# Feed-forward block re-cut into four column chunks, with the remaining gate and up columns moved to the seven-product scheme and pool depths adjusted

A Trainium2 kernel in Tile, reviewed for correctness before it was run.

## The reference

~~~python
import jax, jax.numpy as jnp
from jax import lax
import numpy as np
D_MODEL = 1024
BATCH = 1
SEQ = 512
DEPTH = 2
N_MIXERS = 2
N_POOL_LAYERS = (DEPTH + 1) // 2
N_MLA_LAYERS = DEPTH // 2
POOL_WINDOWS = (2, 4, 8, 16)
N_POOL_GROUPS = len(POOL_WINDOWS)
POOL_GROUP = D_MODEL // N_POOL_GROUPS
N_HEADS = D_MODEL // 128
QK_NOPE = 128
QK_ROPE = 64
QK_HEAD = QK_NOPE + QK_ROPE
V_HEAD = 128
Q_LORA = 3 * D_MODEL // 4
KV_LORA = D_MODEL // 4
ROPE_THETA = 10000.0
Q_BLOCK = 128
D_FF = 2816
FFN_HALF = 0.5
EPS = 1e-6
kernel_name = "hybrid_pool_mla_macaron_trunk"
def rmsnorm(x, gain):
    x32 = x.astype(jnp.float32)
    y = x32 * lax.rsqrt(jnp.mean(x32 * x32, axis=-1, keepdims=True) + EPS)
    return (y * gain.astype(jnp.float32)).astype(x.dtype)
def swiglu(h, w_gate, w_up, w_down):
    return (jax.nn.silu(h @ w_gate) * (h @ w_up)) @ w_down
def pool_mixer(h, w, scale):
    B, S, D = h.shape
    u = h.astype(jnp.float32).reshape(B, S, N_POOL_GROUPS, POOL_GROUP)
    cs = jnp.pad(jnp.cumsum(u, axis=1), ((0, 0), (1, 0), (0, 0), (0, 0)))
    sums = []
    for g, w_len in enumerate(POOL_WINDOWS):
        c = cs[:, :, g]
        lower = jnp.pad(c[:, :S + 1 - w_len], ((0, 0), (w_len - 1, 0), (0, 0)))
        sums.append(c[:, 1:] - lower)
    window_sum = jnp.stack(sums, axis=2)
    t = jnp.arange(S)
    count = jnp.minimum(t[:, None] + 1, jnp.array(POOL_WINDOWS, jnp.int32)[None, :])
    pooled = window_sum / count.astype(jnp.float32)[None, :, :, None] - u
    y = jnp.einsum('bsgc,gcd->bsgd', pooled.astype(h.dtype), w).reshape(B, S, D)
    return y * scale
def rope_tail(x, cos, sin):
    x_nope, x_pe = jnp.split(x, [QK_NOPE], axis=-1)
    x1, x2 = jnp.split(x_pe, 2, axis=-1)
    c = cos[:, :, None, :].astype(x.dtype)
    s = sin[:, :, None, :].astype(x.dtype)
    return jnp.concatenate([x_nope, x1 * c - x2 * s, x2 * c + x1 * s], axis=-1)
def causal_attention(q, k, v):
    B, S, H, Dq = q.shape
    nb = S // Q_BLOCK
    qb = q.reshape(B, nb, Q_BLOCK, H, Dq).transpose(1, 0, 3, 2, 4)
    kt = k.transpose(0, 2, 1, 3)
    vt = v.transpose(0, 2, 1, 3)
    kpos = jnp.arange(S)
    scale = QK_HEAD ** -0.5
    def one_block(args):
        q_blk, blk = args
        s = jnp.einsum('bhqd,bhkd->bhqk', q_blk, kt,
                       preferred_element_type=jnp.float32) * scale
        qpos = blk * Q_BLOCK + jnp.arange(Q_BLOCK)
        s = jnp.where(kpos[None, :] <= qpos[:, None], s, -jnp.inf)
        p = jax.nn.softmax(s, axis=-1).astype(vt.dtype)
        return jnp.einsum('bhqk,bhkv->bhqv', p, vt)
    out = lax.map(one_block, (qb, jnp.arange(nb)))
    return out.transpose(1, 0, 3, 2, 4).reshape(B, S, H, V_HEAD)
def mla_mixer(h, cos, sin, w_in, q_norm, w_q_up, kv_norm, w_kv_up,
              q_head_norm, k_head_norm, w_out):
    B, S, _ = h.shape
    lat = h @ w_in
    cq, ckv, k_pe = jnp.split(lat, [Q_LORA, Q_LORA + KV_LORA], axis=-1)
    q = (rmsnorm(cq, q_norm) @ w_q_up).reshape(B, S, N_HEADS, QK_HEAD)
    kv = (rmsnorm(ckv, kv_norm) @ w_kv_up).reshape(B, S, N_HEADS, QK_NOPE + V_HEAD)
    k_nope, v = jnp.split(kv, [QK_NOPE], axis=-1)
    k = jnp.concatenate(
        [k_nope, jnp.broadcast_to(k_pe[:, :, None, :], (B, S, N_HEADS, QK_ROPE))], axis=-1)
    q = rope_tail(rmsnorm(q, q_head_norm), cos, sin)
    k = rope_tail(rmsnorm(k, k_head_norm), cos, sin)
    o = causal_attention(q, k, v)
    return o.reshape(B, S, N_HEADS * V_HEAD) @ w_out
def setup_inputs(seed: int = 0) -> dict:
    key = jax.random.key(seed)
    ks = jax.random.split(key, 24)
    f32 = jnp.float32
    def dense(k, shape, fan_in):
        return jax.random.normal(k, shape, f32) * fan_in ** -0.5
    def gain(k, shape):
        return 1.0 + 0.05 * jax.random.normal(k, shape, f32)
    x = jax.random.normal(ks[0], (BATCH, SEQ, D_MODEL), f32)
    offsets = jax.random.randint(ks[1], (BATCH, 1), 0, 4096, dtype=jnp.int32)
    positions = (jnp.arange(SEQ, dtype=jnp.int32)[None, :] + offsets).astype(jnp.int32)
    return {
        "x": x,
        "positions": positions,
        "ffn1_norm": gain(ks[2], (DEPTH, D_MODEL)),
        "ffn1_w_gate": dense(ks[3], (DEPTH, D_MODEL, D_FF), D_MODEL),
        "ffn1_w_up": dense(ks[4], (DEPTH, D_MODEL, D_FF), D_MODEL),
        "ffn1_w_down": dense(ks[5], (DEPTH, D_FF, D_MODEL), D_FF),
        "mix_norm": gain(ks[6], (DEPTH, D_MODEL)),
        "pool_w": dense(ks[7], (N_POOL_LAYERS, N_POOL_GROUPS, POOL_GROUP, POOL_GROUP), POOL_GROUP),
        "pool_scale": gain(ks[8], (N_POOL_LAYERS, D_MODEL)),
        "mla_w_in": dense(ks[9], (N_MLA_LAYERS, D_MODEL, Q_LORA + KV_LORA + QK_ROPE), D_MODEL),
        "mla_q_norm": gain(ks[10], (N_MLA_LAYERS, Q_LORA)),
        "mla_w_q_up": dense(ks[11], (N_MLA_LAYERS, Q_LORA, N_HEADS * QK_HEAD), Q_LORA),
        "mla_kv_norm": gain(ks[12], (N_MLA_LAYERS, KV_LORA)),
        "mla_w_kv_up": dense(ks[13], (N_MLA_LAYERS, KV_LORA, N_HEADS * (QK_NOPE + V_HEAD)), KV_LORA),
        "mla_q_head_norm": gain(ks[14], (N_MLA_LAYERS, QK_HEAD)),
        "mla_k_head_norm": gain(ks[15], (N_MLA_LAYERS, QK_HEAD)),
        "mla_w_out": dense(ks[16], (N_MLA_LAYERS, N_HEADS * V_HEAD, D_MODEL), N_HEADS * V_HEAD),
        "ffn2_norm": gain(ks[17], (DEPTH, D_MODEL)),
        "ffn2_w_gate": dense(ks[18], (DEPTH, D_MODEL, D_FF), D_MODEL),
        "ffn2_w_up": dense(ks[19], (DEPTH, D_MODEL, D_FF), D_MODEL),
        "ffn2_w_down": dense(ks[20], (DEPTH, D_FF, D_MODEL), D_FF),
    }
def reference(x, positions, ffn1_norm, ffn1_w_gate, ffn1_w_up, ffn1_w_down, mix_norm,
              pool_w, pool_scale, mla_w_in, mla_q_norm, mla_w_q_up, mla_kv_norm,
              mla_w_kv_up, mla_q_head_norm, mla_k_head_norm, mla_w_out,
              ffn2_norm, ffn2_w_gate, ffn2_w_up, ffn2_w_down):
    inv_freq = 1.0 / (ROPE_THETA ** (jnp.arange(0, QK_ROPE, 2, dtype=jnp.float32) / QK_ROPE))
    ang = positions.astype(jnp.float32)[..., None] * inv_freq
    cos, sin = jnp.cos(ang), jnp.sin(ang)
    for i in range(DEPTH):
        h = rmsnorm(x, ffn1_norm[i])
        x = x + FFN_HALF * swiglu(h, ffn1_w_gate[i], ffn1_w_up[i], ffn1_w_down[i])
        h = rmsnorm(x, mix_norm[i])
        j = i // N_MIXERS
        if i % N_MIXERS == 0:
            x = x + pool_mixer(h, pool_w[j], pool_scale[j])
        else:
            x = x + mla_mixer(h, cos, sin, mla_w_in[j], mla_q_norm[j], mla_w_q_up[j],
                              mla_kv_norm[j], mla_w_kv_up[j], mla_q_head_norm[j],
                              mla_k_head_norm[j], mla_w_out[j])
        h = rmsnorm(x, ffn2_norm[i])
        x = x + FFN_HALF * swiglu(h, ffn2_w_gate[i], ffn2_w_up[i], ffn2_w_down[i])
    return x
_drawn_inputs = setup_inputs
def setup_inputs(seed=0):
    import zlib
    import numpy as np
    out = dict(_drawn_inputs(seed))
    spreads = {}
    factors = {'mla_q_norm': 8.0, 'mla_kv_norm': 7.697, 'mla_q_head_norm': 8.0, 'mla_k_head_norm': 8.0}
    for name, (base, spread) in spreads.items():
        noise = np.random.default_rng([zlib.crc32(name.encode()), seed]).standard_normal(out[name].shape)
        drawn = base * np.exp(spread * noise) if base else spread * noise
        out[name] = __import__('jax').numpy.asarray(drawn.astype(out[name].dtype))
    for name, factor in factors.items():
        out[name] = (out[name] * factor).astype(out[name].dtype)
    return out
~~~

## The kernel before

This version passed the check below.

Parts that the change does not touch are left out, as marked.

~~~python
from contextlib import ExitStack
import numpy as np
import concourse.bass as bass
import concourse.tile as tile
from concourse import mybir
from concourse._compat import with_exitstack
F32 = mybir.dt.float32
F32R = mybir.dt.float32r
I32 = mybir.dt.int32
BF16 = mybir.dt.bfloat16
AF = mybir.ActivationFunctionType
ALU = mybir.AluOpType
AX = mybir.AxisListType
PSUM = bass.MemoryType.PSUM
P = 128
D = 1024
S = 512
FF = 2816
KD = D // P
NT = S // P
NFT = FF // P
THIRDS = ((0, 8), (8, 16), (16, 22))
WINDOWS = (2, 4, 8, 16)
H = 8
DN, DR = 128, 64
QL, KVL = 768, 256
KQ, KKV = QL // P, KVL // P
EPS = 1e-6
WC = 1024
BW = P + 16
NEG = -1.0e30
MAGIC = 12582912.0
TWO_PI = 2.0 * np.pi
G_FFN1, G_MIX, G_FFN2 = 0, 16, 32
G_PS, G_Q, G_KV, G_QN, G_KN = 48, 56, 62, 64, 65
NG = 66
INV_FREQ_BITS = np.array(
    [
        0x3F800000, 0x3F3FF911, 0x3F0FF59A, 0x3ED7E89B, 0x3EA1E89B, 0x3E72D423, 0x3E361887, 0x3E088D77,
        0x3DCCCCCD, 0x3D99940D, 0x3D6655C2, 0x3D2CBA15, 0x3D0186E3, 0x3CC2434F, 0x3C91AD39, 0x3C5A7BF2,
        0x3C23D70A, 0x3BF5B9B0, 0x3BB8449C, 0x3B8A2E77, 0x3B4F3E38, 0x3B1B690D, 0x3AE91528, 0x3AAEC98E,
        0x3A83126F, 0x3A44948C, 0x3A136A16, 0x39DD1725, 0x39A5CB60, 0x3978A815, 0x393A7753, 0x390BD472,
    ],
# ... lines 44 to 48 left out
def _pieces(v, bits):
    out = []
    for n in bits:
        p = _bits(v, n)
        out.append(p)
        v -= p
    out.append(float(np.float32(v)))
    return out
def _wrapped(v):
    pi2 = np.longdouble("6.283185307179586476925286766559005768")
    v = np.longdouble(v)
    return float(v - np.rint(v / pi2) * pi2)
@with_exitstack
def trunk(ctx: ExitStack, tc: tile.TileContext, a: dict, out: bass.AP):
    nc = tc.nc
    cp = ctx.enter_context(tc.tile_pool(name="cp", bufs=1))
    xp = ctx.enter_context(tc.tile_pool(name="xp", bufs=1))
    sp = ctx.enter_context(tc.tile_pool(name="sp", bufs=39))
    wp = ctx.enter_context(tc.tile_pool(name="wp", bufs=3))
    kp = ctx.enter_context(tc.tile_pool(name="kp", bufs=2))
    tp = ctx.enter_context(tc.tile_pool(name="tp", bufs=2))
    pa = ctx.enter_context(tc.tile_pool(name="pa", bufs=6, space=PSUM))
    pb = ctx.enter_context(tc.tile_pool(name="pb", bufs=2, space=PSUM))
    def acc():
        return pa.tile([P, S], F32, tag="acc", name="acc")
    def aux():
        return pb.tile([P, S], F32, tag="aux", name="aux")
    def slot(shape=None):
        return sp.tile(shape or [P, S], F32R, tag="slot", name="slot")
    def work(shape=None):
        return kp.tile(shape or [P, S], F32, tag="work", name="work", bufs=6)
    def small(n, dt=F32, tag=None, bufs=3):
        return tp.tile([P, n], dt, tag=tag or f"sm{n}", name="small", bufs=bufs)
    def mm(ps, lhsT, rhs, start, stop, skip=False):
        nc.tensor.matmul(ps, lhsT, rhs, start=start, stop=stop, skip_group_check=skip)
    def mm3(ps, w, x, first, last):
        mm(ps, w[0], x[0], first, False)
        mm(ps, w[0], x[1], False, False)
        mm(ps, w[1], x[0], False, last)
    def split(src, hi, lo, scale=None):
        if scale is None:
            nc.scalar.activation(hi, src, AF.Copy)
            nc.vector.tensor_tensor(out=lo, in0=src, in1=hi.bitcast(F32), op=ALU.subtract)
        else:
            nc.scalar.activation(hi, src, AF.Copy, scale=scale)
            nc.vector.scalar_tensor_tensor(
                out=lo, in0=src, scalar=scale, in1=hi.bitcast(F32), op0=ALU.mult, op1=ALU.subtract
            )
    def load_w(src, cols):
        raw = wp.tile([P, WC], F32, tag="raw", name="raw")
        hi = wp.tile([P, WC], F32R, tag="whi", name="whi")
        lo = wp.tile([P, WC], F32R, tag="wlo", name="wlo")
# ... lines 101 to 103 left out
    gains = cp.tile([P, NG], F32, name="gains")
    nc.scalar.dma_start(gains, a["gains"])
    xs = [xp.tile([P, S], F32, tag=f"x{j}", name=f"x{j}") for j in range(KD)]
    ident = cp.tile([P, P], F32, name="ident")
    ones = cp.tile([P, P], F32, name="ones")
    nc.vector.memset(ones, 1.0)
    nc.scalar.activation(small(1, tag="mx", bufs=6), ones[:, 0:1], AF.Copy)
    def rsqrt(v, n, out=None):
        i = small(n, I32, tag=f"rsi{n}")
# ... lines 113 to 116 left out
        )
        for last in (False, False, True):
            t = small(n, tag=f"rst{n}")
            nc.vector.tensor_mul(t, y, y)
            nc.vector.scalar_tensor_tensor(
                out=t, in0=t, scalar=-0.5, in1=v, op0=ALU.mult, op1=ALU.mult
            )
            y2 = out if last and out is not None else small(n, tag=f"rsy{n}")
            nc.vector.scalar_tensor_tensor(
                out=y2, in0=t, scalar=1.5, in1=y, op0=ALU.add, op1=ALU.mult
# ... lines 127 to 129 left out
    class Prep:
        def __init__(self, gcol, adder=None):
            self.gcol, self.halves, self.sq = gcol, [], None
            self.adder = adder or nc.vector
        def halve(self, j):
            hi, lo = slot(), slot()
            split(xs[j], hi, lo, gains[:, self.gcol + j : self.gcol + j + 1])
            self.halves.append((hi, lo))
        def square(self, j):
            if self.sq is None:
                self.sq = kp.tile([P, S], F32, tag="sqacc", name="sqacc", bufs=1)
                nc.scalar.activation(self.sq, xs[j], AF.Square)
            else:
                q = work()
                nc.scalar.activation(q, xs[j], AF.Square)
                self.adder.tensor_tensor(out=self.sq, in0=self.sq, in1=q, op=ALU.add)
        def add(self, j):
            steps = (self.square, self.halve) if j >= KD - 1 else (self.halve, self.square)
            for step in steps:
                step(j)
        def rstd(self):
# ... lines 151 to 155 left out
            return rsqrt(v, NT, tp.tile([P, NT], F32, tag="rstd", name="rstd", bufs=2))
        def rstd_rows(self, r):
            ps = aux()
            for i in range(NT):
                dg = tp.tile([P, P], F32, tag="diag", name="diag", bufs=2)
                nc.vector.tensor_scalar(dg, ident, r[:, i : i + 1], None, op0=ALU.mult)
                mm(ps[:, i * P : (i + 1) * P], ones, dg, True, True)
            rows = kp.tile([P, S], F32, tag="rows", name="rows", bufs=2)
            nc.scalar.activation(rows, ps, AF.Copy)
            return rows
    def opening(wg, wu, prep):
        half = WC // 2
        ws = []
        for _ in range(2):
            ws.append([
                wp.tile([P, WC], dt, tag=t, name=t)
                for t, dt in (("raw", F32), ("whi", F32R), ("wlo", F32R))
            ])
        def load_half(e):
            for w, (raw, _, _) in zip((wg, wu), ws):
                nc.sync.dma_start(
                    raw[:, e * half : (e + 1) * half], w[:, e * half : (e + 1) * half]
                )
        def split_half(e):
            hs = slice(e * half, (e + 1) * half)
            for raw, hi, lo in ws:
                split(raw[:, hs], hi[:, hs], lo[:, hs])
        def load_x(j):
            nc.sync.dma_start(xs[j], a["xT"][j])
# ... lines 185 to 188 left out
        load_half(1)
        for j in range(4, KD):
            load_x(j)
        nc.sync.dma_start(ident, a["ident"])
        ps = [acc(), acc()]
        for k in range(KD):
            prep.halve(k)
            if k % 4 == 0:
                split_half(k // 4)
            ks = slice(k * P, (k + 1) * P)
            for p, (_, hi, lo) in zip(ps, ws):
                mm3(p, (hi[:, ks], lo[:, ks]), prep.halves[k], k == 0, k == KD - 1)
        for k in (*range(1, KD), 0):
            prep.square(k)
        return ps
    def ffn(n, layer, prep, nxt, first=False, final=False):
        wg, wu, wd = (a[f"ffn{n}_{k}"] for k in ("gate", "up", "down"))
        with tc.tile_pool(name="fp", bufs=1) as fp:
            ffn_in(fp, wg[layer], wu[layer], wd[layer], prep, nxt, first, final)
    def ffn_in(fp, wg, wu, wd, prep, nxt, first, final):
        xh = prep.halves
        C = S // 2
        KH = KD // 2
        rows = None
        def product(w, x, turned=False, then=None):
            hi, lo = load_w(w, WC)
            p = acc()
            for i in range(KD):
                if then and i == KD - 4:
                    then()
                k = i % 2 * KH + i // 2 if turned else i
                ks = slice(k * P, (k + 1) * P)
                mm3(p, (hi[:, ks], lo[:, ks]), x[k], i == 0, i == KD - 1)
            return p
        def scaled(p):
            z = work()
            nc.vector.tensor_mul(z, p, rows)
            return z
        lower, upper = slice(0, C), slice(C, S)
        def gated(zg, zu):
            z = zg[-1][1]
            for cs, g in zg:
                nc.scalar.activation(z[:, cs], g[:, cs] if g is z else g, AF.Silu)
            return halved(z, zu)
        def halved(z, zu):
            nc.vector.tensor_mul(z, z, zu)
            h = slot(), slot()
            split(z, *h)
            return h
        xn, ts, kept = [None] * KD, {}, []
        def extra():
            return fp.tile([P, S], F32R, tag="t", name="t", bufs=10)
        def normed(k):
            tag, dt = (("s", F32), ("s", F32), ("chi", F32R), ("clo", F32R))[k]
            both = fp.tile([P, 2 * S], dt, tag=tag, name=tag, bufs=2)
            both = both.bitcast(F32) if dt is F32R else both
            kept.append(both)
            for e, j in enumerate((k, KH + k)):
                t = both[:, e * S : (e + 1) * S]
                nc.vector.scalar_tensor_tensor(
                    out=t, in0=xs[j], scalar=gains[:, prep.gcol + j : prep.gcol + j + 1],
                    in1=rows, op0=ALU.mult, op1=ALU.mult,
                )
                xn[j] = (extra(), extra()) if j == KD - 1 else (slot(), slot())
                split(t, *xn[j])
        def x_sums(k):
            b12, b11, b22, b21 = (kept[k][:, c * C : (c + 1) * C] for c in range(4))
            t = [work(), work()]
            t1, t2, t3, t4 = (x[:, c * C : (c + 1) * C] for x in t for c in range(2))
            for out, x, y in ((t1, b12, b11), (t2, b22, t1), (t3, b22, b12), (t4, b21, t2)):
                nc.vector.tensor_tensor(out=out, in0=x, in1=y, op=ALU.subtract)
            for e in range(2):
                new = extra if k < 2 else slot
                hi, lo = new(), new()
                split(t[e], hi, lo)
                ts[k, 2 * e] = hi[:, :C], lo[:, :C]
                ts[k, 2 * e + 1] = hi[:, C:], lo[:, C:]
        def w_sums(top, low):
            hw = WC // 2
            rt = wp.tile([P, WC], F32, tag="raw", name="raw")
            rl = wp.tile([P, WC], F32, tag="raw", name="raw")
            nc.sync.dma_start(rt, top)
            nc.sync.dma_start(rl, low)
            a11, a12, a21, a22 = rt[:, :hw], rt[:, hw:], rl[:, :hw], rl[:, hw:]
            s12 = fp.tile([P, WC], F32, tag="s", name="s", bufs=2)
            s34 = fp.tile([P, WC], F32, tag="s", name="s", bufs=2)
            s1, s2, s3, s4 = s12[:, :hw], s12[:, hw:], s34[:, :hw], s34[:, hw:]
            for out, x, y, op in (
                (s1, a21, a22, ALU.add), (s2, s1, a11, ALU.subtract),
                (s3, a11, a21, ALU.subtract), (s4, a12, s2, ALU.subtract),
            ):
                nc.vector.tensor_tensor(out=out, in0=x, in1=y, op=op)
            def halves(pool, src, n, tag, bufs=None):
                hi = pool.tile([P, n], F32R, tag=tag + "hi", name="hi", bufs=bufs)
                lo = pool.tile([P, n], F32R, tag=tag + "lo", name="lo", bufs=bufs)
                split(src, hi, lo)
                return [(hi[:, c : c + hw], lo[:, c : c + hw]) for c in range(0, n, hw)]
            a11, a12 = halves(wp, rt, WC, "w")
            s1, s2 = halves(wp, s12, WC, "w")
            s3, s4 = halves(fp, s34, WC, "c", 2)
            (a22,) = halves(fp, a22, hw, "d", 1)
            return a11, a12, a22, s1, s2, s3, s4
        class Two:
            def __init__(self, w, f):
                self.w = w[f], w[f + 1]
            def load(self):
                a11, a12, a22, s1, s2, s3, s4 = w_sums(*self.w)
                self.r, self.q = acc()[:, :C], acc()
                self.z = fp.tile([P, 2 * S], F32, tag="z", name="z", bufs=3)
                self.kept = fp.tile([P, 3 * C], F32, tag="m", name="m", bufs=2)
                r, q = self.r, self.q
                ql, qu = q[:, :C], q[:, C:]
                self.products = {
                    1: (r, a11, half(0, 1), True, False), 6: (r, s2, summed(1), False, False),
                    5: (r, s1, summed(0), False, False), 3: (r, s4, half(1, 0), False, True),
                    7: (qu, s3, summed(2), True, False), 2: (ql, a12, half(1, 1), False, False),
                    4: (qu, a22, summed(3), False, True),
                }
            def product(self, n):
                block(*self.products[n])
                c = [slice(e * C, (e + 1) * C) for e in range(4)]
                if n in (1, 6, 7):
                    part = self.r if n != 7 else self.q[:, C:]
                    nc.scalar.activation(self.kept[:, c[(1, 6, 7).index(n)]], part, AF.Copy)
                elif n == 5:
                    plus(self.z[:, c[2]], self.r, self.kept[:, c[2]])
                elif n == 4:
                    z = self.z.rearrange("p (e b t) -> p e b t", e=2, b=2)[:, :, 1]
                    two = "p (e t) -> p e t"
                    plus(
                        z, self.q.rearrange(two, e=2), self.kept[:, : 2 * C].rearrange(two, e=2)
                    )
        def twos(todo):
            last = None
            for two in (*todo, None):
                if two:
                    two.load()
                if not last or not two:
                    one = last or two
                    for n in (5, 4, 3) if last else (1, 7, 6, 2):
                        one.product(n)
                else:
                    for one, n in (
                        (last, 5), (two, 1), (last, 4), (two, 7), (two, 6), (last, 3), (two, 2)
                    ):
                        one.product(n)
                if last:
                    yield last
                last = two
        def silu(two):
            nc.scalar.activation(two.z[:, :C], two.r, AF.Silu)
            nc.scalar.activation(two.z[:, C:], two.z[:, C:], AF.Silu)
            return two.z
        def times(z, two):
            for cs, u in ((slice(0, C), two.r), (slice(C, 2 * S), two.z[:, C:])):
                nc.vector.tensor_mul(z[:, cs], z[:, cs], u)
            for e in range(2):
                h = slot(), slot()
                split(z[:, e * S : (e + 1) * S], *h)
                hs.append(h)
        def plus(out, x, y):
            nc.vector.tensor_tensor(out=out, in0=x, in1=y, op=ALU.add)
        def half(i, j):
            return lambda k: [t[:, j * C : (j + 1) * C] for t in xn[i * KH + k]]
        def summed(i):
            return lambda k: ts[k, i]
        def block(p, w, xk, first, last):
            for k in range(KH):
                ks = slice(k * P, (k + 1) * P)
                for e, (i, j) in enumerate(((0, 0), (0, 1), (1, 0))):
                    mm(
                        p, w[i][:, ks], xk(k)[j], first and k == 0 and e == 0,
                        last and k == KH - 1 and e == 2, skip=True,
                    )
        for f0, f1 in THIRDS:
            hs = []
            for f in range(f0, min(f1, 4), 2):
                if first and f == 0:
                    pg, pu = opening(wg[0], wu[0], prep)
                else:
                    pg = product(wg[f], xh)
                    if f == 2:
                        normed(0)
                    pu = product(wu[f], xh)
                    if f == 2:
                        normed(1)
                if rows is None:
                    r = prep.rstd()
                qg = product(wg[f + 1], xh)
                if rows is None:
                    rows = prep.rstd_rows(r)
                zs = scaled(pg), scaled(pu)
                if f == 2:
                    normed(2)
                hs.append(gated([(slice(0, S), zs[0])], zs[1]))
                qu = product(wu[f + 1], xh)
                zs = scaled(qg), scaled(qu)
                if f == 2:
                    normed(3)
                hs.append(gated([(slice(0, S), zs[0])], zs[1]))
            if f0 == 0:
                us, zu = [], None
                for e in range(4, 8):
                    u = product(wu[e], xn, e == 4)
                    if e < 6:
                        zu = zu if zu is not None else fp.tile([P, 2 * S], F32, tag="z", name="z", bufs=3)
                        z = zu[:, (e - 4) * S : (e - 3) * S]
                        nc.scalar.activation(z, u, AF.Copy)
                        u = z
                    us.append(u)
                    x_sums(e - 4)
                for e, gate in enumerate(twos([Two(wg, 4), Two(wg, 6)])):
                    z = silu(gate)
                    for i, u in enumerate(us[2 * e : 2 * e + 2]):
                        hs.append(halved(z[:, i * S : (i + 1) * S], u))
            else:
                z = None
                for e, two in enumerate(twos([Two(w, f) for f in range(f0, f1, 2) for w in (wg, wu)])):
                    if e % 2 == 0:
                        z = silu(two)
                    else:
                        times(z, two)
            nf = f1 - f0
            for m in range(KD):
                hi, lo = load_w(wd[m][:, f0 * P : f1 * P], nf * P)
                nc_ = 2 if final and f1 == NFT and m == KD - 1 else 1
                for e in range(nc_):
                    p = acc()
                    cs = slice(e * S // nc_, (e + 1) * S // nc_)
                    for f in range(nf):
                        fs = slice(f * P, (f + 1) * P)
                        h = hs[f][0][:, cs], hs[f][1][:, cs]
                        mm3(p[:, cs], (hi[:, fs], lo[:, fs]), h, f == 0, f == nf - 1)
                    nc.vector.scalar_tensor_tensor(
                        out=xs[m][:, cs], in0=p[:, cs], scalar=0.5, in1=xs[m][:, cs],
                        op0=ALU.mult, op1=ALU.add,
                    )
                    if final and f1 == NFT:
                        nc.sync.dma_start(out[m][:, cs], xs[m][:, cs])
                if f1 == NFT and not final:
                    nxt.add(m)
    def pool_layer(prep, nxt):
        with tc.tile_pool(name="pp", bufs=1) as pp:
            braw = pp.tile([P, 2, 4, BW], F32, name="braw")
            nc.scalar.dma_start(braw, a["band"])
            band = pp.tile([P, 2, 4, 3 * P], F32R, name="band")
            nc.gpsimd.memset(band.rearrange("p v g t -> p (v g t)").bitcast(F32), 0.0)
            nc.scalar.activation(band[:, :, :, P : P + BW], braw, AF.Copy)
            corr = pp.tile([P, 4, 16], F32, name="corr")
            nc.scalar.dma_start(corr, a["corr"])
            psc = pp.tile([P, KD], F32, name="psc")
            for g in range(4):
# ... lines 441 to 443 left out
                )
            xh = prep.halves
            ws, zs, uh = {}, {}, {}
            def maps(q, i):
                if q not in ws:
                    ws[q] = load_w(a["pool_w"][q], WC)
                whi, wlo = ws[q]
                ts = slice(i * P, (i + 1) * P)
                zs[q, i] = p = acc()
                for e in range(2):
                    g = 2 * q + e
                    for k in range(2):
                        w = slice((2 * e + k) * 256, (2 * e + k + 1) * 256)
                        x = xh[2 * g + k]
                        mm3(
                            p[:, e * 256 : (e + 1) * 256],
                            (x[0][:, ts], x[1][:, ts]), (whi[:, w], wlo[:, w]),
                            k == 0, k == 1,
                        )
            def halve(q, i):
                uh[q, i] = hi, lo = slot(), slot()
                split(zs[q, i], hi, lo, rstd[:, i : i + 1])
            def pools(q, m):
                g = 2 * q + m // 2
                ms = slice(m * P, (m + 1) * P)
                p = acc()
                for i in range(NT):
                    at = min(i, 2) * P
                    b = P if i < NT - 1 else 0
                    for e in range(2):
                        mm(
                            p[:, at : at + 2 * P], uh[q, i][e][:, ms],
                            band[:, min(i, 1), g, b : b + 2 * P], i == 0 and e == 0,
                            i == NT - 1 and e == 1, skip=True,
                        )
                m += 4 * q
# ... lines 480 to 505 left out
    def rope_tables():
        n = NT * 32
        with tc.tile_pool(name="rp", bufs=1) as rp:
            def tmp(name, dt=F32):
                return rp.tile([P, n], dt, name=name)
            pos_i = rp.tile([P, NT], I32, name="pos_i")
# ... lines 512 to 514 left out
            hg = rp.tile([P, 2, 64], F32, name="hg")
            nc.sync.dma_start(hg, a["rope_gains"])
            pos = rp.tile([P, NT], F32, name="pos")
# ... lines 518 to 566 left out
            for w, name in enumerate("qk"):
                t1 = cp.tile([P, NT, 64], F32, name=f"t1{name}")
                t2 = cp.tile([P, NT, 64], F32, name=f"t2{name}")
# ... lines 570 to 578 left out
    def mla_layer(prep, nxt):
        with tc.tile_pool(name="mp", bufs=1) as mp:
            mask_f = work()
            nc.scalar.dma_start(mask_f[:, :P], a["mask"])
            mask = mp.tile([P, P], BF16, name="mask")
            nc.scalar.activation(mask, mask_f[:, :P], AF.Copy)
            ident_b = mp.tile([P, P], BF16, name="ident_b")
            nc.scalar.activation(ident_b, ident, AF.Copy)
            gqk = mp.tile([P, 1], F32, name="gqk")
            nc.vector.tensor_mul(gqk, gains[:, G_QN : G_QN + 1], gains[:, G_KN : G_KN + 1])
            def keep(n, name):
                return mp.tile([P, n], F32, name=name)
            def turned(src):
                p = aux()
                for i in range(NT):
                    nc.tensor.transpose(p[:, i * P : (i + 1) * P], src(i), ident)
                return p
            xh = prep.halves
            lat, sums = {}, {}
            def latent(m):
                hi, lo = load_w(a["w_in"][m], WC)
                p = acc()
                for k in range(KD):
                    ks = slice(k * P, (k + 1) * P)
                    mm3(p, (hi[:, ks], lo[:, ks]), xh[k], k == 0, k == KD - 1)
                lat[m] = (slot(), slot())
                split(p, *lat[m], gains[:, G_Q + m : G_Q + m + 1])
                e = m // KQ
                if e not in sums:
                    sums[e] = kp.tile([P, S], F32, tag="rows", name="lsq", bufs=2)
                    nc.scalar.activation(sums[e], p, AF.Square)
                else:
                    q = work()
                    nc.scalar.activation(q, p, AF.Square)
                    nc.vector.tensor_add(sums[e], sums[e], q)
# ... lines 614 to 616 left out
            raw = wp.tile([P, WC], F32, tag="raw", name="raw")
            both = wp.tile([P, WC], F32R, tag="whi", name="whi")
            nc.sync.dma_start(raw[:, : KD * DR], a["w_kpe"])
            wv = both.rearrange("p (k e f) -> p k e f", k=KD, e=2)
            split(
                raw[:, : KD * DR].rearrange("p (k f) -> p k f", k=KD), wv[:, :, 0], wv[:, :, 1]
            )
            pk = acc()
            for k in range(KD):
                for e in range(2):
                    mm(
                        pk, both[:, k * P : (k + 1) * P], xh[k][e],
                        k == 0 and e == 0, k == KD - 1 and e == 1,
                    )
            kfm = work()
            nc.scalar.activation(kfm, pk, AF.Copy)
            pv = turned(lambda i: kfm[:, i * P : (i + 1) * P]).rearrange(
                "p (i e f) -> p i e f", i=NT, e=2
            )
            kraw = work()[:, : NT * DR]
            kraw_v = kraw.rearrange("p (i f) -> p i f", i=NT)
            nc.scalar.activation(kraw_v, pv[:, :, 0], AF.Copy)
            nc.vector.tensor_tensor(out=kraw_v, in0=pv[:, :, 1], in1=kraw_v, op=ALU.add)
            def rotated(dst, src, tab, heads):
                t1, t2 = tab
                def b(t, lo, hi):
                    n = hi - lo
                    return t[:, :, lo:hi].unsqueeze(2).broadcast_to([P, NT, heads, n])
                tmp = work([P, NT, 2, 64])[:, :, :heads, :]
                nc.vector.tensor_tensor(
                    out=tmp[:, :, :, 0:32], in0=src[:, :, :, 32:64], in1=b(t2, 0, 32), op=ALU.mult
# ... lines 648 to 653 left out
            krot = mp.tile([P, NT, DR], F32, name="krot")
            rotated(krot.unsqueeze(2), kraw_v.unsqueeze(2), tabs["k"], 1)
            r2, skp = keep(NT, "r2"), keep(NT, "skp")
            nc.vector.tensor_mul(r2, r, r)
            ksq = work()[:, : NT * DR]
            nc.scalar.activation(ksq, kraw, AF.Square)
            nc.vector.tensor_reduce(
# ... lines 661 to 685 left out
            def rsqrt_of(ss, f2, more=None):
                v = tp.tile([P, NT, 2], F32, tag="v8", name="v8", bufs=2)
                nc.vector.tensor_tensor(out=v, in0=ss, in1=bh(f2), op=ALU.mult)
                if more is not None:
                    nc.vector.tensor_tensor(out=v, in0=v, in1=bh(more), op=ALU.add)
                vf = v.rearrange("p i h -> p (i h)")
# ... lines 692 to 695 left out
            def project(c, got):
                qsb = mp.tile([P, NT, 2, DN + DR], F32, tag="qsb", name="qsb", bufs=2)
                kn = mp.tile([P, NT, 2, DN], F32, tag="kn", name="kn", bufs=2)
                vhi = mp.tile([P, NT, 2, DN], F32R, tag="vhi", name="vhi", bufs=2)
                vlo = mp.tile([P, NT, 2, DN], F32R, tag="vlo", name="vlo", bufs=2)
                ss = tp.tile([P, 2, NT, 2], F32, tag="ss", name="ss", bufs=2)
                fq = tp.tile([P, NT, 2], F32, tag="fq", name="fq", bufs=2)
                kpe = mp.tile([P, NT, 2, 2, DR], F32, tag="kpe", name="kpe", bufs=2)
                got += [qsb, kn, kpe, vhi, vlo, fq]
                hi, lo = load_w(a["w_kv"][c], WC)
                for i in range(NT):
                    ts = slice(i * P, (i + 1) * P)
                    p = acc()
                    for k in range(KKV):
                        x = lat[KQ + k]
                        ws = slice(k * 512, (k + 1) * 512)
                        mm3(
                            p, (x[0][:, ts], x[1][:, ts]), (hi[:, ws], lo[:, ws]),
                            k == 0, k == KKV - 1,
                        )
                    pv = p.rearrange("p (h e d) -> p h e d", h=2, e=2)
                    nc.scalar.activation(kn[:, i], pv[:, :, 0, :], AF.Copy)
                    for h in range(2):
                        junk = work()
                        nc.scalar.activation(
                            junk[:, :DN], pv[:, h, 0, :], AF.Square,
# ... lines 722 to 726 left out
                fkn = tp.tile([P, NT, 2], F32, tag="fkn", name="fkn", bufs=2)
                fkp = tp.tile([P, NT, 2], F32, tag="fkp", name="fkp", bufs=2)
                nc.vector.tensor_tensor(out=fkn, in0=y, in1=bh(be), op=ALU.mult)
                nc.vector.tensor_tensor(out=fkp, in0=y, in1=bh(r), op=ALU.mult)
                def scaled(h, i):
# ... lines 732 to 738 left out
                    )
                todo = [(h, i) for h in range(2) for i in range(NT)]
                ws3 = [load_w(a["w_q"][c, e], 2 * 384) for e in range(3)]
                for i in range(NT):
                    ts = slice(i * P, (i + 1) * P)
                    p = acc()
                    for k in range(KQ):
                        hi, lo = ws3[k // 2]
                        x = lat[k]
                        ws = slice(k % 2 * 384, (k % 2 + 1) * 384)
                        mm3(
                            p[:, :384], (x[0][:, ts], x[1][:, ts]), (hi[:, ws], lo[:, ws]),
                            k == 0, k == KQ - 1,
                        )
                        if k % 2 and k < KQ - 1:
                            if todo:
                                scaled(*todo.pop(0))
                            yield 4.5
                    nc.scalar.activation(
                        qsb[:, i].rearrange("p h d -> p (h d)"), p[:, :384], AF.Copy
                    )
                    for h in range(2):
                        junk = work()
                        nc.scalar.activation(
                            junk[:, :192], p[:, h * 192 : (h + 1) * 192], AF.Square,
# ... lines 764 to 767 left out
                qpe = mp.tile([P, NT, 2, 2, DR], F32, tag="qpe", name="qpe")
                got.append(qpe)
                rotated(qpe[:, :, :, 0], qsb[:, :, :, DN:], tabs["q"], 2)
                nc.scalar.activation(qpe[:, :, :, 1], qpe[:, :, :, 0], AF.Copy)
                y = rsqrt_of(ss[:, 0], al2)
                nc.vector.tensor_tensor(out=fq, in0=y, in1=bh(al), op=ALU.mult)
# ... lines 774 to 777 left out
            class Head:
# ... lines 779 to 782 left out
                def turn(self):
                    h = self.h
                    self.knt, self.qnt = (slot(), slot()), (slot(), slot())
                    split(turned(lambda i: self.kn[:, i, h]), *self.knt)
                    split(turned(lambda i: self.qsb[:, i, h, :DN]), *self.qnt, scale=gqk)
                def turn_rot(self):
                    h = self.h
                    self.kpt, self.qpt = (slot(), slot()), slot()
                    split(
                        turned(lambda i: self.kpe[:, i, h].rearrange("p a d -> p (a d)")), *self.kpt
                    )
                    p = turned(lambda i: self.qpe[:, i, h].rearrange("p a d -> p (a d)"))
                    nc.scalar.activation(self.qpt, p, AF.Copy)
                    nc.vector.tensor_tensor(
                        out=self.qpt[DR:], in0=p[DR:], in1=self.qpt[DR:].bitcast(F32),
                        op=ALU.subtract,
                    )
                def scores(self, half):
                    for i in (2 * half, 2 * half + 1):
                        n = (i + 1) * P
                        m = max(n, 2 * P)
                        ts = slice(i * P, n)
                        p = acc()
                        mm3(
                            p[:, :m], (self.qnt[0][:, ts], self.qnt[1][:, ts]),
                            (self.knt[0][:, :m], self.knt[1][:, :m]), True, False,
                        )
                        for e in range(2):
                            mm(p[:, :m], self.qpt[:, ts], self.kpt[e][:, :m], False, False)
                        mm(p[:, ts], ident_b, mask, False, True)
                        mx = small(1, tag="mx", bufs=6)
                        nc.vector.reduce_max(out=mx, in_=p[:, :n], axis=AX.X)
                        b = small(1, tag="nb", bufs=6)
                        f = self.fq[:, i, self.h : self.h + 1]
                        nc.vector.tensor_scalar(b, mx, f, -1.0, op0=ALU.mult, op1=ALU.mult)
                        pr = work()
                        sm = small(1, tag="sm", bufs=6)
                        nc.scalar.activation(
# ... lines 821 to 828 left out
                def turn_p(self, half):
                    pts = [[slot([P, 2, 2 * P]) for _ in range(half + 1)] for _ in range(2)]
                    for t in pts:
                        nc.gpsimd.memset(t[-1][:, 1, :P].bitcast(F32), 0.0)
# ... lines 833 to 845 left out
                def values(self, half):
# ... lines 847 to 857 left out
                    if half == 1:
                        o = slot(), slot()
                        split(self.po, *o)
                        self.o.append(o)
            def project_out(c, half, os, last=False):
                hi, lo = load_w(a["w_out"][c, half], WC)
                for m in range(4):
# ... lines 865 to 952 left out
def _constants():
# ... lines 954 to 963 left out
    freq = np.tile(_inv_freq(), (P, NT)).astype(np.float32)
# ... lines 965 to 970 left out
def kernel(**inputs):
# ... lines 972 to 1002 left out
    aps = {
        k: nc.dram_tensor(f"in_{k}", x.shape, mybir.dt.from_np(x.dtype), kind="ExternalInput").ap()
        for k, x in arrays.items()
    }
    out = nc.dram_tensor("out_xT", (KD, P, S), F32, kind="ExternalOutput").ap()
# ... lines 1008 to 1013 left out
~~~

## The change

The feed-forward hidden columns are now processed as `CHUNKS = ((0, 4), (4, 10), (10, 16), (16, 22))` in place of three larger groups. The first four column tiles use ordinary three-term products while the normalised input is prepared. Every later gate and up pair uses the seven-product block scheme, which saves matmul work on up tiles 4 to 7. The input sums for that scheme are formed during the first chunk's down projection, and the freed space pays for one more `work` buffer and a second `d` buffer.

~~~diff
--- before.py
+++ after.py
@@ -18,9 +18,9 @@
 FF = 2816
 KD = D // P
 NT = S // P
 NFT = FF // P
-THIRDS = ((0, 8), (8, 16), (16, 22))
+CHUNKS = ((0, 4), (4, 10), (10, 16), (16, 22))
 WINDOWS = (2, 4, 8, 16)
 H = 8
 DN, DR = 128, 64
 QL, KVL = 768, 256
@@ -75,9 +75,9 @@
         return pb.tile([P, S], F32, tag="aux", name="aux")
     def slot(shape=None):
         return sp.tile(shape or [P, S], F32R, tag="slot", name="slot")
     def work(shape=None):
-        return kp.tile(shape or [P, S], F32, tag="work", name="work", bufs=6)
+        return kp.tile(shape or [P, S], F32, tag="work", name="work", bufs=7)
     def small(n, dt=F32, tag=None, bufs=3):
         return tp.tile([P, n], dt, tag=tag or f"sm{n}", name="small", bufs=bufs)
     def mm(ps, lhsT, rhs, start, stop, skip=False):
         nc.tensor.matmul(ps, lhsT, rhs, start=start, stop=stop, skip_group_check=skip)
@@ -209,17 +209,14 @@
         xh = prep.halves
         C = S // 2
         KH = KD // 2
         rows = None
-        def product(w, x, turned=False, then=None):
+        def product(w, x):
             hi, lo = load_w(w, WC)
             p = acc()
             for i in range(KD):
-                if then and i == KD - 4:
-                    then()
-                k = i % 2 * KH + i // 2 if turned else i
-                ks = slice(k * P, (k + 1) * P)
-                mm3(p, (hi[:, ks], lo[:, ks]), x[k], i == 0, i == KD - 1)
+                ks = slice(i * P, (i + 1) * P)
+                mm3(p, (hi[:, ks], lo[:, ks]), x[i], i == 0, i == KD - 1)
             return p
         def scaled(p):
             z = work()
             nc.vector.tensor_mul(z, p, rows)
@@ -236,9 +233,9 @@
             split(z, *h)
             return h
         xn, ts, kept = [None] * KD, {}, []
         def extra():
-            return fp.tile([P, S], F32R, tag="t", name="t", bufs=10)
+            return fp.tile([P, S], F32R, tag="t", name="t", bufs=6)
         def normed(k):
             tag, dt = (("s", F32), ("s", F32), ("chi", F32R), ("clo", F32R))[k]
             both = fp.tile([P, 2 * S], dt, tag=tag, name=tag, bufs=2)
             both = both.bitcast(F32) if dt is F32R else both
@@ -257,9 +254,9 @@
             t1, t2, t3, t4 = (x[:, c * C : (c + 1) * C] for x in t for c in range(2))
             for out, x, y in ((t1, b12, b11), (t2, b22, t1), (t3, b22, b12), (t4, b21, t2)):
                 nc.vector.tensor_tensor(out=out, in0=x, in1=y, op=ALU.subtract)
             for e in range(2):
-                new = extra if k < 2 else slot
+                new = extra if k == 0 else slot
                 hi, lo = new(), new()
                 split(t[e], hi, lo)
                 ts[k, 2 * e] = hi[:, :C], lo[:, :C]
                 ts[k, 2 * e + 1] = hi[:, C:], lo[:, C:]
@@ -285,9 +282,9 @@
                 return [(hi[:, c : c + hw], lo[:, c : c + hw]) for c in range(0, n, hw)]
             a11, a12 = halves(wp, rt, WC, "w")
             s1, s2 = halves(wp, s12, WC, "w")
             s3, s4 = halves(fp, s34, WC, "c", 2)
-            (a22,) = halves(fp, a22, hw, "d", 1)
+            (a22,) = halves(fp, a22, hw, "d", 2)
             return a11, a12, a22, s1, s2, s3, s4
         class Two:
             def __init__(self, w, f):
                 self.w = w[f], w[f + 1]
@@ -359,9 +356,9 @@
                     mm(
                         p, w[i][:, ks], xk(k)[j], first and k == 0 and e == 0,
                         last and k == KH - 1 and e == 2, skip=True,
                     )
-        for f0, f1 in THIRDS:
+        for f0, f1 in CHUNKS:
             hs = []
             for f in range(f0, min(f1, 4), 2):
                 if first and f == 0:
                     pg, pu = opening(wg[0], wu[0], prep)
@@ -385,32 +382,20 @@
                 zs = scaled(qg), scaled(qu)
                 if f == 2:
                     normed(3)
                 hs.append(gated([(slice(0, S), zs[0])], zs[1]))
-            if f0 == 0:
-                us, zu = [], None
-                for e in range(4, 8):
-                    u = product(wu[e], xn, e == 4)
-                    if e < 6:
-                        zu = zu if zu is not None else fp.tile([P, 2 * S], F32, tag="z", name="z", bufs=3)
-                        z = zu[:, (e - 4) * S : (e - 3) * S]
-                        nc.scalar.activation(z, u, AF.Copy)
-                        u = z
-                    us.append(u)
-                    x_sums(e - 4)
-                for e, gate in enumerate(twos([Two(wg, 4), Two(wg, 6)])):
-                    z = silu(gate)
-                    for i, u in enumerate(us[2 * e : 2 * e + 2]):
-                        hs.append(halved(z[:, i * S : (i + 1) * S], u))
-            else:
+            if f0:
                 z = None
-                for e, two in enumerate(twos([Two(w, f) for f in range(f0, f1, 2) for w in (wg, wu)])):
+                todo = [Two(w, f) for f in range(f0, f1, 2) for w in (wg, wu)]
+                for e, two in enumerate(twos(todo)):
                     if e % 2 == 0:
                         z = silu(two)
                     else:
                         times(z, two)
             nf = f1 - f0
             for m in range(KD):
+                if f0 == 0 and m % 2:
+                    x_sums(m // 2)
                 hi, lo = load_w(wd[m][:, f0 * P : f1 * P], nf * P)
                 nc_ = 2 if final and f1 == NFT and m == KD - 1 else 1
                 for e in range(nc_):
                     p = acc()
~~~

## The check

The check is the build for the chip, then a run in the instruction-level simulator with its race detector on. The run must end, and the outputs must be finite and agree with the reference within bounds. The ways it can end:

A. it passes
B. a data race: two accesses to the same memory (SBUF, PSUM or DRAM) that nothing orders, a PSUM bank conflict among them
C. a semaphore race: a wait that different increments can meet, or an increment or clear that is not ordered with a wait and can change what the wait sees
D. deadlock or hang: instructions wait on each other for ever, whether the build finds the cycle, the simulator stops, or the run times out
E. NaN or inf turns up in an output or on the way
F. wrong values: finite, but they differ from the reference by more than the check allows
G. a read of memory that was never written or still holds another tile's data, or an access out of bounds
H. the build refuses the kernel: no space, an operand or instruction that the hardware rules do not allow, or a check of the builder such as low-precision accumulation
I. the chip stops the program with an error

## The review, before the run

**Slots of `sp` (39).** This is the tightest count.
- In chunk 0, `prep.halves` holds 16, `hs` reaches 8, and `xn` takes 14 because `j == KD - 1` uses `extra()`. That is 38 at most.
- `x_sums` for k = 1, 2, 3 now takes 12 slots through `new = extra if k == 0 else slot`. These calls come after `qu = product(wu[f + 1], xh)`, the last reader of the halves, so 16 slots are dead. Live: 8 + 14 + 12 = 34.
- Later chunks hold 14 + 12 + 12 = 38. The next chunk's `hs` follows the down projection that last reads the old one.
- In the last chunk `nxt.add(m)` needs up to 16 slots. By then `xn` and `ts` are dead, so at most 12 + 16 = 28 are live.

Program order always finds a free slot, so there is no slot deadlock.

**`fp` tags.**
- `t` has `bufs=6`: two tiles for `xn[7]` and four for `x_sums(0)`. Exactly six are made per `fp` pool.
- `s` (2) holds `kept[0]` and `kept[1]` until `x_sums(0)` and `x_sums(1)`. The first `w_sums` comes after all four calls. `chi` and `clo` hold `kept[2]` and `kept[3]` on the same terms.
- `d` goes from 1 to 2, which only loosens a wait.
- `z` (3) loses its `zu` user. At most two `z` tiles are live in program order.

**Coverage of the sums.** `if f0 == 0 and m % 2: x_sums(m // 2)` fires at m = 1, 3, 5, 7 and gives k = 0 to 3. `block` reads `ts[k, i]` for the same four k. All are written before chunk (4, 10).

**Updates of `xs`.** Chunk 0's down projection overwrites `xs[m]` before some sums are formed. `x_sums` reads only `kept`, which `normed` filled from the old `xs` during the f = 2 trip. `prep.square`, `prep.halve` and `rstd` also come earlier, so no updated value enters the norm. Tile tracks the write after those reads.

**Chunk indexing.** Starts 4, 6, 8; 10, 12, 14; 16, 18, 20 cover every pair once. `todo` alternates gate and up, so `e % 2` selects `silu` or `times`. Each chunk appends six entries to `hs`, and `nf` is 6. For chunk 0, `range(0, 4, 2)` appends four. Down weight widths are 512 and 768, both within `WC`.

**Weight layout.** `product` and `w_sums` both treat `wu[f]` as eight consecutive K blocks. Up tiles 4 to 7 can therefore enter `Two` without a new host layout.

**PSUM.** `acc` (6) loses the `us` holders. In `q`, product 7 starts the bank and product 2 follows with `first` false, in both orders inside `twos`. The Trainium skill's PSUM page says a start clears the whole bank's bits. Product 2 therefore overwrites its half, and product 4 accumulates on both. `r` starts with product 1. This path is unchanged.

**SBUF space, the place deserving least trust.**
- `fp` loses 8 KiB per partition on `t` and gains 4 KiB on `d`; `kp` gains 2 KiB. The FFN peak falls by 2 KiB.
- `kp` stays open in every phase, so the MLA, rope and pool phases each grow by 2 KiB.
- Before the change, the shared pools come to about 156 KiB (`sp` 78, `wp` 36, `kp` 18, `xp` 16, the rest small). With 66 KiB of `fp`, the passing version fitted about 222 KiB.
- The visible `mp` tiles total about 50 KiB, so MLA now needs about 208 KiB. Left-out lines would have to hide over 10 KiB to matter.
- `pp` is about 17 KiB. The visible `rp` temporaries are half a KiB each.

**Numerics.** Four more up tiles go through fp32 sums and hi/lo splits, as 32 of the 44 gate and up tiles already did. Rounding grows slightly. The large q and k gains amplify it, but not by a new order.

**Races and semaphores.** Tile derives all waits. No manual wait, alias or engine assignment is added. The removed `turned` and `then` arguments have no remaining visible caller.

Chances: A 0.90, B 0.01, C 0.005, D 0.025, E 0.005, F 0.02, G 0.01, H 0.02, I 0.005.
Forecast: A

## The result

The version passed the check. It also gave the right result on a Trainium2 chip.

## Which parts matter

Each of these was run through the same check:

- the change without its part at lines 79 to 213 (from `return kp.tile(shape or [P, S], F32, tag="work", name="work", bufs=6)`) of the kernel before: passed the check

## Why

The version passes because the new chunk sizes, the smaller `t` pool and the moved sums fit one another. The pass itself is shown. The slips below are worked out from the code and were not run.

**Slots of `sp`.** The pool has 39.
- In the first chunk, `prep.halves` holds 16, `xn` 14 and `hs` 8, which makes 38.
- The last reader of the halves is `qu = product(wu[f + 1], xh)` on the f = 2 trip. It stands before the down projection, where `x_sums` takes 12 more, so 34 are live there.
- Each later chunk needs at most 14 + 12 + 12 = 38.

The last sum holds only because a chunk has at most six tiles. The line `new = extra if k == 0 else slot` moved four tiles into `sp`. With an eight-tile chunk kept, `hs` would need 16 and the total would be 42. The older `hs` tiles, earlier in code, are released only after the down projection. The later `hs` pair would wait for them, and the down projection needs that pair. That is a deadlock over slots (not run).

**The `t` tag.** Its `bufs=6` equals the tiles made: two for `xn[7]` and four for `x_sums(0)`. Had the test stayed `k < 2`, ten tiles would be made. The seventh, in `x_sums(1)`, stands after the first six, whose last readers are the blocks of the final chunk, later still. Those blocks, or blocks whose sums they add to, read what `x_sums(1)` makes, so nothing could be released (not run).

**The sums and the residual.** The down projection writes `out=xs[m][:, cs]` while sums are still being formed. `x_sums` does not read `xs`. It reads `kept[k]`, which `normed` filled on the f = 2 trip, before any down projection. Sums taken from `xs` at that point would give finite, wrong values (not run).

**Coverage.** `if f0 == 0 and m % 2:` fires at m = 1, 3, 5, 7, so `x_sums(m // 2)` makes k = 0 to 3. `block` reads `ts[k, i]` for the same four. All come before the first `w_sums`, which reuses the `s`, `chi` and `clo` tags that held `kept`.

**PSUM.** In the `q` bank, product 7 is the only one with `first` true. Both orders in `twos` put 7 before 2, and 2 before 4. Product 2 finds clear bits in `ql` and overwrites; product 4 adds to `qu` alone. If 2 were issued before 7, it would have no start of its own in that bank. On a chip it would then overwrite or add according to the bits that an earlier tile left (not run).

**Layout and numerics.** `wu[4]` to `wu[7]` have the same eight-block layout that `product` and `w_sums` already used for other tiles. The seven-product scheme now serves 36 of the 44 gate and up tiles, where it served 32. The check shows that the outputs stay within the bounds.

**What the run with a part left out decides.** By the hunk headers, lines 79 and 213 are the `work` depth and the `product` signature. With that part left out, the check also passed. Correctness therefore needs neither the seventh `work` buffer nor the shorter signature.

**Not settled.** No run separates the chunk sizes from the `t` depth, the slot choice or the second `d` buffer. The margin in SBUF and the size of the numerical error are not shown. Nothing shows whether the kernel became faster.

## On a chip

The result states that this version gave the right values on a Trainium2 chip, so the main question that a simulator pass leaves open is answered for that run. The Trainium skill's page "PSUM — Partial Sum Buffer" says that the written bits outlive a kernel and that a wrong accumulation group raises no error. For bits that earlier kernels on the same core left in the `q` bank, the ground is therefore the code's order of product 7 before products 2 and 4, since no repeated runs are shown.

## The review in hindsight

The forecast was right. The deciding step was the slot count: "Later chunks hold 14 + 12 + 12 = 38", together with "Exactly six are made per `fp` pool". These close the places where the change could most easily have hung. The point that `x_sums` reads only `kept` closed the wrong-value suspicion raised by the updates of `xs`.

One statement is wrong: "product 4 accumulates on both". The table entry reads `4: (qu, a22, summed(3), False, True)`, so product 4 writes only the upper half. The lower half, `ql`, receives product 2 alone. The slip did no harm, because the order of 7 before 2 is what matters and the review had that right.

The slot count was given as a bare total. It did not say that the six-tile chunks are what make room for the extra `slot` tiles; with eight tiles the same sum is 42.

SBUF space was named as the place of least trust. The estimate took the earlier passing version as its limit, which was sound with lines left out, and the pass bears it out. The run with a `work` depth of 6 shows that the added buffer was not needed for the check.

## What to carry to other kernels

When a change re-cuts a loop into chunks and also moves tiles between pools, recount every tag at its fullest point. Include the tiles that live across all chunks, because one edit may fit only thanks to another. When work moves into a loop that updates its source in place, find out whether it reads the source or an earlier copy. When matmul groups share a PSUM bank, check that the one with the start flag is issued first in every order the code can produce; the Trainium skill's PSUM page says a mistake there gives wrong numbers and no error.
